# A change to a kernel

A Trainium2 kernel in raw Bass. Each change is traced through the code before it is run; then its result is given, and at the end why.

## The inputs

From the reference program:

~~~python
D_MODEL = 1024
BATCH = 1
SEQ = 256
DEPTH = 2
CHUNK = 64
N_MIXERS = 2
CONV_WIDTH = 31
HGRN_EXPAND = 128
HGRN_HEADS = D_MODEL // HGRN_EXPAND
HEAD_K = HGRN_EXPAND
HEAD_V = D_MODEL // HGRN_HEADS
FFN_DIM = 2816
N_EXPERTS = 8
TOP_K = 2
EXPERT_DIM = 3584
N_EVEN = (DEPTH + 1) // 2
N_ODD = DEPTH // 2
EPS = 1e-6
kernel_name = "hybrid_conformer_hgrn2_moe_trunk"
_drawn_inputs = setup_inputs
def setup_inputs(seed: int = 0) -> dict:
    key = jax.random.key(seed)
    ks = jax.random.split(key, 24)
    d, f32 = D_MODEL, jnp.float32
    def nrm(k, shape, fan_in, scale=1.0):
        return jax.random.normal(k, shape, f32) * (scale * fan_in ** -0.5)
    def gain(k, shape):
        return 1.0 + 0.05 * jax.random.normal(k, shape, f32)
    def bias(k, shape):
        return 0.02 * jax.random.normal(k, shape, f32)
    return {
        "x": jax.random.normal(ks[0], (BATCH, SEQ, d), f32),
        "norm_g": gain(ks[1], (DEPTH, 4, d)),
        "conv_w_in": nrm(ks[2], (N_EVEN, d, 2 * d), d),
        "conv_b_in": bias(ks[3], (N_EVEN, 2 * d)),
        "conv_dw_w": nrm(ks[4], (N_EVEN, CONV_WIDTH, d), CONV_WIDTH),
        "conv_dw_b": bias(ks[5], (N_EVEN, d)),
        "conv_ln_g": gain(ks[6], (N_EVEN, d)),
        "conv_ln_b": bias(ks[7], (N_EVEN, d)),
        "conv_w_out": nrm(ks[8], (N_EVEN, d, d), d),
        "conv_b_out": bias(ks[9], (N_EVEN, d)),
        "hgrn_w_in": nrm(ks[10], (N_ODD, d, 4 * d), d),
        "hgrn_lower_bounds": 0.5 * jax.random.normal(ks[11], (DEPTH, d), f32),
        "hgrn_norm_g": gain(ks[12], (N_ODD, HEAD_V)),
        "hgrn_w_out": nrm(ks[13], (N_ODD, d, d), d),
        "ffn_w_gu": nrm(ks[14], (N_EVEN, d, 2 * FFN_DIM), d),
        "ffn_w_down": nrm(ks[15], (N_EVEN, FFN_DIM, d), FFN_DIM),
        "moe_router": nrm(ks[16], (N_ODD, d, N_EXPERTS), d),
        "moe_w_gu": nrm(ks[17], (N_ODD, N_EXPERTS, d, 2 * EXPERT_DIM), d),
        "moe_w_down": nrm(ks[18], (N_ODD, N_EXPERTS, EXPERT_DIM, d), EXPERT_DIM),
    }
def setup_inputs(seed=0):
    import zlib
    import numpy as np
    out = dict(_drawn_inputs(seed))
    spreads = {}
    factors = {}
    for name, (base, spread) in spreads.items():
        noise = np.random.default_rng([zlib.crc32(name.encode()), seed]).standard_normal(out[name].shape)
        drawn = base * np.exp(spread * noise) if base else spread * noise
        out[name] = __import__('jax').numpy.asarray(drawn.astype(out[name].dtype))
    for name, factor in factors.items():
        out[name] = (out[name] * factor).astype(out[name].dtype)
    return out
~~~

## The kernel

This version passes the check below. Parts that the changes do not touch are left out, as marked.

~~~python
from contextlib import ExitStack
import concourse.bass as bass
from concourse import mybir
F32 = mybir.dt.float32
F32R = mybir.dt.float32r
I32 = mybir.dt.int32
U32 = mybir.dt.uint32
ACT = mybir.ActivationFunctionType
ALU = mybir.AluOpType
AX = mybir.AxisListType
P = 128
EPS = 1e-6
BANK = 512
PIECE = 2048
SCATTER_BANKS = (3, 4, 7, 2)
RAW_RING = 6
SPLIT_RING = 3
def trunk(nc, x, norm_g, conv_w_in, conv_b_in, conv_dw_w, conv_dw_b, conv_ln_g, conv_ln_b,
          conv_w_out, conv_b_out, hgrn_w_in, hgrn_lower_bounds, hgrn_norm_g, hgrn_w_out,
          ffn_w_gu, ffn_w_down, moe_router, moe_w_gu, moe_w_down, out):
    _, S, D = x.shape
    TT = S // P
    KT = D // P
    W = conv_dw_w.shape[1]
    FFN = ffn_w_down.shape[1]
    E = moe_router.shape[2]
    ED = moe_w_down.shape[2]
    HEADS = D // P
    HB = HEADS * TT
    FFN_CHUNK = 256
    FFN_STEPS = FFN // FFN_CHUNK
    MOE_CHUNK = 512
    MOE_STEPS = ED // MOE_CHUNK
# ... lines 34 to 36 left out
    CONV_IN = 0
    CONV_OUT = CONV_IN + 2 * D * KT * P // (P * PIECE)
    FFN0 = CONV_OUT + D * D // (P * PIECE)
    HGRN_QF = FFN0 + 3 * FFN_STEPS
    HGRN_VG = HGRN_QF + 2 * D * D // (P * PIECE)
    HGRN_OUT = HGRN_VG + 2 * D * D // (P * PIECE)
    MOE = HGRN_OUT + D * D // (P * PIECE)
    EXPERT_PIECES = 6 * MOE_STEPS
    EXPERT_TURNS = EXPERT_PIECES // RAW_RING
    with ExitStack() as ctx:
        def sb(name, shape, dt=F32):
            return ctx.enter_context(nc.sbuf_tensor(name, shape, dt))
        def sem(name):
            return ctx.enter_context(nc.semaphore(name))
        raw = sb("raw", [P, RAW_RING, PIECE])
        w_hi = sb("w_hi", [P, SPLIT_RING, PIECE], F32R)
        w_lo = sb("w_lo", [P, SPLIT_RING, PIECE], F32R)
        xt_hi = sb("xt_hi", [P, KT, S], F32R)
        xt_lo = sb("xt_lo", [P, KT, S], F32R)
# ... lines 56 to 58 left out
        row = sb("row", [P, 2, D])
        scratch = sb("scratch", [P, 17408])
        cols = sb("cols", [P, 376])
        ident = sb("ident", [P, P])
        ones = sb("ones", [P, P])
        before = sb("before", [P, P])
# ... lines 65 to 67 left out
        ssq = sb("ssq", [P, TT])
        var = sb("var", [P, HB])
        root = sb("root", [P, HB])
        rstd = sb("rstd", [P, HB])
        newton = sb("newton", [P, 2, HB])
# ... lines 73 to 89 left out
        eps = sb("eps", [P, 1])
        tick = sb("tick", [P, 1])
# ... lines 92 to 100 left out
        tok = Cut.take(TT * D).rearrange("p (t d) -> p t d", t=TT)
        junk = Cut.take(TT * D)
        Cut.at = 3 * TT * D
        biased = Cut.take(TT * D).rearrange("p (t d) -> p t d", t=TT)
# ... lines 105 to 126 left out
        ho = hq.rearrange("p (t d) -> p t d", t=TT)
        hsq = hk
        Cut.at = 0
        mx = Cut.take(TT * D).rearrange("p (t d) -> p t d", t=TT)
        Cut.take(TT * D)
        Cut.take(1024)
        acc = Cut.take(TT * D).rearrange("p (t d) -> p t d", t=TT)
# ... lines 134 to 138 left out
        psum = ctx.enter_context(nc.psum_tensor("psum", [P, 8, BANK], F32))
        LBD = hgrn_lower_bounds.shape[0]
        NG = 0
        B_IN = NG + 8 * KT
        DW_B = B_IN + 2 * KT
        LN_G = DW_B + KT
        LN_B = LN_G + KT
# ... lines 146 to 151 left out
        def tap_col(w, k):
            a, b = divmod(w, HALF_W)
# ... lines 154 to 164 stand in the diff
        row_used = [sem(f"row_used{i}") for i in range(2)]
        consts_ready = sem("consts_ready")
# ... lines 167 to 172 left out
        squares_ready = sem("squares_ready")
        gained = sem("gained")
        tile_done = sem("tile_done")
# ... lines 176 to 178 left out
        root_ready = sem("root_ready")
        normed = sem("normed")
        turned = sem("turned")
        turn_hi = sem("turn_hi")
        turn_lo = sem("turn_lo")
        source_ready = sem("source_ready")
        residual_ready = sem("residual_ready")
# ... lines 186 to 195 left out
        conv_lo = sem("conv_lo")
# ... lines 197 to 243 left out
        out_stored = sem("out_stored")
        block = ctx.enter_context(nc.Block())
        def bank(i, n=1):
            return psum[:, i:i + n, :].rearrange("p b c -> p (b c)")
        @block.sync
        def _(sp):
            def load(p, parts, turns=0):
                if p >= RAW_RING:
                    sp.wait_ge(lo_ready, turns * RAW_RING + (p - RAW_RING + 1))
                for dst, src in parts:
                    sp.dma_start(dst, src).then_inc(raw_loaded[p % RAW_RING], 32 // len(parts))
            def by_channel(p, w, k0, c0, c1=None):
                r = w.rearrange("(k p) n -> p k n", p=P)[:, k0:k0 + 4, :]
                d = raw[:, p % RAW_RING, :].rearrange("p (k n) -> p k n", k=4)
                if c1 is None:
                    return [(d, r[:, :, bass.ds(c0, 512)])]
                return [(d[:, :, 0:256], r[:, :, bass.ds(c0, 256)]), (d[:, :, 256:512], r[:, :, bass.ds(c1, 256)])]
# ... lines 261 to 267 stand in the diff
                (DW_B, LN_G, conv_dw_b.rearrange("l (k c) -> (l k) c", c=P)),
                (LN_G, LN_B, conv_ln_g.rearrange("l (k c) -> (l k) c", c=P)),
# ... lines 270 to 272 left out
            for a, b, src in first_group:
                sp.dma_start(prow[a:b, 0, :], src).then_inc(rows_loaded, 16)
# ... lines 275 to 323 left out
            sp.wait_ge(tables_ready, 1)
            jobs = sp.value_load(jobs_n[0:1, 0:1], min_val=E, max_val=JOBS)
# ... lines 326 to 334 stand in the diff
            nc.gpsimd.memset(ones[:], 1.0).then_inc(consts_ready, 1)
            nc.gpsimd.iota(slot_i[:], pattern=[[1, P]], base=0, channel_multiplier=0)
# ... lines 337 to 355 left out
        def _(pe):
            mm = nc.tensor.matmul
            def wait_hi(p, turns=0):
# ... lines 359 to 374 stand in the diff
                    wv = part[:, p % SPLIT_RING, :].rearrange("p (k n) -> p k n", k=4)
                    for kk in range(4):
                        for b in range(4):
                            for rhs in rhss:
                                first = kh == 0 and kk == 0 and b % 2 == 0 and part is w_hi and rhs is xt_hi
                                last = mm(psum[:, banks + b // 2, (b % 2) * S:(b % 2 + 1) * S],
                                          wv[:, kk, b * P:(b + 1) * P], rhs[:, 4 * kh + kk, :],
# ... lines 382 to 415 stand in the diff
            pe.wait_ge(rows_loaded, 8 * 16)
            n = (W - HALF_W) * KT
            nc.tensor.transpose(psum[:, 4, 0:ROWS0], prow[0:ROWS0, 0, :], ident[0:ROWS0, 0:ROWS0])
            nc.tensor.transpose(psum[:, 4, P:P + HALF_W * KT], prow[0:HALF_W * KT, 1, :],
                                ident[0:HALF_W * KT, 0:HALF_W * KT])
            nc.tensor.transpose(psum[:, 4, P + HALF_W * KT:P + HALF_W * KT + n], prow[0:n, 2, :],
                                ident[0:n, 0:n]).then_inc(cols_turned, 1)
# ... lines 423 to 429 left out
            def channel_sum(k):
                if k in PE_CONV:
                    pe.wait_ge(tensor_conv_done, PE_CONV.index(k) + 1)
# ... lines 433 to 445 stand in the diff
            conv_taps(1)
            for k in range(4):
                channel_sum(k)
            conv_taps(2)
            for k in range(4, KT):
                last = channel_sum(k)
            last.then_inc(mean_sum, 1)
            for k in range(KT):
# ... lines 454 to 463 stand in the diff
                    for t in range(TT):
                        last = nc.tensor.transpose(psum[:, 2, k * S + t * P:k * S + (t + 1) * P],
                                                   hid[:, t * 256 + k * P:t * 256 + (k + 1) * P], ident[:])
                last.then_inc(ffn_turned, 1)
            def ffn_hidden(k, t):
                return ht_hi[:, k * S + t * P:k * S + (t + 1) * P], ht_lo[:, k * S + t * P:k * S + (t + 1) * P]
# ... lines 470 to 483 stand in the diff
                for j in range(2):
# ... lines 485 to 493 stand in the diff
                for kh in range(2):
                    channel_out(HGRN_QF + 2 * c + kh, kh, 2 * (c % 2))
            def scores(n):
# ... lines 497 to 500 left out
                for b in range(HEADS if n == len(LEVELS) + 1 else HB):
# ... lines 502 to 513 left out
                    last = mm(out_b, keys, queries, start=True, stop=True)
                last.then_inc(level_scores, 1)
            pe.wait_ge(k_ready, 4)
            pe.wait_ge(q_ready, 4)
            for n in range(8):
# ... lines 519 to 525 stand in the diff
            scores(len(LEVELS) + 1)
            pe.wait_ge(level_taken, len(LEVELS) + 2)
            pe.wait_ge(vg_out, 4)
            for t in range(TT):
                for hd in range(HEADS):
                    o = psum[:, 4 + 2 * t + hd // 4, (hd % 4) * P:(hd % 4 + 1) * P]
                    b = (hd * TT + t) * P
                    if t:
                        mm(o, s_cross[:, hd * P:(hd + 1) * P], hv[:, hd * P:(hd + 1) * P], start=True, stop=False)
# ... lines 535 to 548 stand in the diff
                        last = mm(psum[:, 7, t * E:(t + 1) * E], a[:, k, t * P:(t + 1) * P], b[:, k, :],
                                  start=i == 0 and k == 0, stop=i == 2 and k == KT - 1)
            last.then_inc(logits_done, 1)
# ... lines 552 to 559 left out
            def moe_turn(n):
                pe.wait_ge(moe_hid, n + 2)
                for k in range(4):
                    last = nc.tensor.transpose(psum[:, 2, k * P:(k + 1) * P], hid[:, k * P:(k + 1) * P], ident[:])
                last.then_inc(moe_turned, 1)
            def slot_hidden(k0):
                return lambda k, t: (ht_hi[:, (k0 + k) * P:(k0 + k + 1) * P],
                                     ht_lo[:, (k0 + k) * P:(k0 + k + 1) * P])
# ... lines 568 to 580 stand in the diff
                    for t in range(TT):
                        last = mm(psum[:, 3 + k // 4, (k % 4) * P:(k % 4 + 1) * P], mx[:, t, k * P:(k + 1) * P],
                                  pick[:, t, :], start=t == 0, stop=t == TT - 1)
                    if k % 4 == 3:
                        last.then_inc(gathered, 1)
            def scatter(j):
                pe.wait_ge(y_ready, j + 1)
                pe.wait_ge(pick_t_ready, j + 1)
                for t in range(TT):
                    for half in range(2):
                        mm(psum[:, SCATTER_BANKS[2 * t + half], :], pick_t[:, t * P:(t + 1) * P],
                           ysb[:, half * BANK:(half + 1) * BANK], start=True, stop=True).then_inc(scattered, 1)
            gather(0)
            with pe.Fori(0, jobs) as j:
# ... lines 595 to 604 stand in the diff
                last.then_inc(pick_turned, 1)
                moe_step(j * MOE_STEPS, turns, True)
                with pe.Fori(1, MOE_STEPS - 1) as c:
                    moe_step(j * MOE_STEPS + c, turns + c)
                n = j * MOE_STEPS + (MOE_STEPS - 1)
                moe_turn(n)
# ... lines 611 to 617 stand in the diff
        def _(act):
            fn = nc.scalar.activation
            warmed = [0]
            def hi(p, turns=0):
                act.wait_ge(raw_loaded[p % RAW_RING], turns * 32 + 32 * (p // RAW_RING + 1))
                if p >= SPLIT_RING:
                    act.wait_ge(piece_used, turns * RAW_RING + (p - SPLIT_RING + 1))
                fn(w_hi[:, p % SPLIT_RING, :], raw[:, p % RAW_RING, :], ACT.Copy).then_inc(hi_ready, 1)
            def load_table(func):
                fn(warm[:, warmed[0]:warmed[0] + 1], ones[:, 0:1], func)
# ... lines 628 to 670 stand in the diff
                for w in taps:
# ... lines 672 to 674 left out
                    fn(diag[:, w, :], ident[:], ACT.Copy, scale=cols[:, col:col + 1]).then_inc(diag_ready, 1)
            def gate_sigmoid(c):
# ... lines 677 to 679 left out
                for b in range(2):
                    k = 2 * c + b
                    fn(conv_sig[:, 2 * (c % 2) + b, :], psum[:, 2 * (c % 2) + 1, b * S:(b + 1) * S], ACT.Sigmoid,
                       bias=cols[:, B_IN + KT + k:B_IN + KT + k + 1]).then_inc(glu_sig, 1)
            def take_conv(i):
                k = PE_CONV[i]
                act.wait_ge(diag_used, W * (i + 1))
                fn(conv_y[:, k, :], psum[:, 6 + i % 2, 0:S], ACT.Identity,
                   bias=cols[:, DW_B + k:DW_B + k + 1]).then_inc(tensor_conv_done, 1)
# ... lines 689 to 715 left out
            for k in range(KT):
                act.wait_ge(conv_scaled, k + 1)
                fn(conv_sq[:, k, :], conv_y[:, k, :], ACT.Silu, scale=cols[:, LN_G + k:LN_G + k + 1],
                   bias=cols[:, LN_B + k:LN_B + k + 1]).then_inc(conv_act, 1)
                if k % 2:
                    act.wait_ge(conv_act, k + 1)
                    fn(xt_hi[:, k - 1:k + 1, :], conv_sq[:, k - 1:k + 1, :], ACT.Copy).then_inc(conv_hi, 1)
# ... lines 723 to 732 stand in the diff
            def ffn_act(c, p):
                fn(act_sb.rearrange("p (t n) -> p t n", t=TT), psum[:, 0:TT, 0:FFN_CHUNK], ACT.Silu).then_inc(
                    ffn_silu, 1)
            def ffn_round(c):
                act.wait_ge(ffn_turned, c + 1)
                fn(ht_hi[:], bank(2), ACT.Copy).then_inc(ffn_ht_hi, 1)
# ... lines 739 to 752 left out
            hi(HGRN_QF)
# ... lines 754 to 762 stand in the diff
            for c in range(4):
                used(HGRN_QF + 2 * c + 1)
                fn(hk[:, c * 512:(c + 1) * 512], bank(2 * (c % 2) + 1), ACT.Sigmoid).then_inc(qf_sig, 1)
                fn(hq[:, c * 512:(c + 1) * 512], bank(2 * (c % 2)), ACT.Sigmoid).then_inc(qf_sig, 1)
# ... lines 767 to 791 left out
            fn(hog, hog, ACT.Silu).then_inc(og_ready, 1)
            for t in range(TT):
                act.wait_ge(o_proj, t + 1)
                fn(hsq[:, t * D:(t + 1) * D], bank(4 + 2 * t, 2), ACT.Square).then_inc(o_squared, 1)
            load_table(ACT.Sqrt)
            for t in range(TT):
# ... lines 798 to 811 stand in the diff
            jobs = act.value_load(jobs_n[0:1, 0:1], min_val=E, max_val=JOBS)
            def moe_act(n, p, turns):
                act.wait_ge(piece_used, turns * RAW_RING + (p + 1))
                act.wait_ge(moe_hid, n + 1)
                fn(act_sb, bank(0), ACT.Silu).then_inc(moe_silu, 1)
# ... lines 817 to 837 left out
            with act.Fori(0, jobs) as j:
# ... lines 839 to 852 left out
                for p in range(2):
                    hi(MOE + 4 + p, turns + (MOE_STEPS - 1))
                moe_round(n + (MOE_STEPS - 1))
# ... lines 856 to 862 stand in the diff
            steps = [0]
            def step(ins):
                steps[0] += 1
                ins.then_inc(dve_step, 1)
                dve.wait_ge(dve_step, steps[0])
            def lo(p, turns=0):
                dve.wait_ge(hi_ready, turns * RAW_RING + (p + 1))
                v.tensor_tensor(w_lo[:, p % SPLIT_RING, :], raw[:, p % RAW_RING, :],
                                w_hi[:, p % SPLIT_RING, :].bitcast(F32), ALU.subtract).then_inc(lo_ready, 1)
            def inverse_root(r, va, ro, nw):
                step(v.reciprocal(ro, ro))
# ... lines 874 to 925 stand in the diff
            UNROLL = 6
            def glu(c):
                for b in range(2):
                    k = 2 * c + b
                    dve.wait_ge(glu_sig, k + 1)
                    ins = v.scalar_tensor_tensor(
# ... lines 932 to 984 left out
            for k in range(KT):
                v.scalar_tensor_tensor(out=conv_y[:, k, :], in0=conv_y[:, k, :], scalar=-0.5, in1=conv_r,
                                       op0=ALU.mult, op1=ALU.mult).then_inc(conv_scaled, 1)
            for n in range(4):
                dve.wait_ge(conv_hi, n + 1)
                pair = slice(2 * n, 2 * n + 2)
                v.tensor_tensor(xt_lo[:, pair, :], conv_sq[:, pair, :], xt_hi[:, pair, :].bitcast(F32),
                                ALU.subtract).then_inc(conv_lo, 1)
            lo(CONV_OUT + 3)
# ... lines 994 to 1014 stand in the diff
            step(v.tensor_tensor(lb_c[:, 0, :], lb_t[:, 3, :], lb_t[:, 5, :], ALU.mult))
            step(v.tensor_scalar(lb_c[:, 1, :], lb_c[:, 0, :], -1.0, 1.0, ALU.mult, ALU.add))
# ... lines 1017 to 1042 left out
            lo(HGRN_QF - 1)
            ffn_mult(FFN_STEPS - 1)
# ... lines 1045 to 1053 stand in the diff
                part = slice(c * 512, (c + 1) * 512)
                dve.wait_ge(qf_sig, 2 * c + 1)
                for k in (2 * c, 2 * c + 1):
                    one = slice(k * S, (k + 1) * S)
                    ins = v.tensor_scalar(lev[0][:, one], hk[:, one], lb_c[:, 1, k:k + 1], lb_c[:, 0, k:k + 1],
# ... lines 1059 to 1133 left out
            for t in range(TT):
                one = slice(t * HEADS, (t + 1) * HEADS)
# ... lines 1136 to 1140 left out
            for t in range(TT):
                one = slice(t * HEADS, (t + 1) * HEADS)
# ... lines 1143 to 1145 left out
                inverse_root(rstd[:, one], var[:, one], root[:, one], newton[:, 0, one])
                scale = rstd[:, one].rearrange("p (b a) -> p b a", a=1).to_broadcast([P, HEADS, P])
# ... lines 1148 to 1163 stand in the diff
            v.tensor_tensor(router_lo[:], router[:], router_hi[:].bitcast(F32), ALU.subtract).then_inc(router_split, 1)
# ... lines 1165 to 1171 stand in the diff
                step(v.max(top[:, t, :], logits[:, t, :]))
                step(v.max_index(top_i[:, t, :], top[:, t, :], logits[:, t, :]))
            step(v.tensor_copy(top_f[:], top_i[:]))
            v.tensor_tensor(weight[:, 0, :], top[:, :, 1], top[:, :, 0], ALU.subtract).then_inc(gate_arg, 1)
# ... lines 1176 to 1242 left out
            with dve.Fori(0, jobs) as j:
# ... lines 1244 to 1256 left out
                moe_rest(n + (MOE_STEPS - 1))
                gather_rest(j + 1)
# ... lines 1259 to 1265 stand in the diff
def kernel(**inputs):
    import numpy as np
# ... lines 1268 to 1279 left out
~~~

## The check

Each version is built for the chip and then run in the instruction-level simulator with its race detector on. The run must end, and the outputs must be finite and agree with the reference within bounds. A version can fail by a data race, a semaphore race, a deadlock, NaN or inf, wrong values, a read of memory that it has not written, or a refusal by the build. The simulator fills memory that was never written with NaN and refuses most reads of bytes that still belong to an earlier tile. The race detector takes semaphore waits and drains, with what follows from them, as order. Queue order serves between TensorE's matmuls and transposes, except in the row-tile case below; on another engine it does not order a compute instruction's write after an earlier compute instruction's read, whatever the distance. It also counts as data races, when nothing orders them, two engines on one PSUM bank and 32-partition quadrant, reads included; two matmuls from different row tiles of one tiling mode into one bank and quadrant; and two Pool instructions in which different Q7 cores both read or both write the same 16 partitions, the cores being counted from each operand's start partition. A wait on an engine's compute instruction covers its earlier compute instructions. Most reads of SBUF or PSUM bytes last written under another tensor's name are refused, padding included.

## Change 1, to the kernel above

~~~diff
--- before.py
+++ after.py
@@ -154,11 +154,15 @@
             return TAPS + a * (HALF_W * KT) + b * KT + k
         def group_bank(n):
             return 4 + 2 * (n % 2)
+        def norm_no(n, t, pre):
+            if n < 0:
+                return t
+            return TT + 2 * TT * n + (t if n == 3 else 2 * t + pre)
         raw_loaded = [sem(f"raw_loaded{i}") for i in range(RAW_RING)]
         hi_ready = sem("hi_ready")
         lo_ready = sem("lo_ready")
         piece_used = sem("piece_used")
-        x_loaded = sem("x_loaded")
+        x_loaded = [sem(f"x_loaded{t}") for t in range(TT)]
         rows_loaded = sem("rows_loaded")
         small_loaded = sem("small_loaded")
         row_loaded = [sem(f"row_loaded{i}") for i in range(2)]
@@ -261,7 +265,8 @@
             def by_row(p, w, r0):
                 d = raw[:, p % RAW_RING, :].rearrange("p (k n) -> p k n", k=2)
                 return [(d, w[bass.ds(r0, 2 * P), :].rearrange("(k p) n -> p k n", p=P))]
-            sp.dma_start(h[:], x[0].rearrange("(t p) d -> p t d", p=P)).then_inc(x_loaded, 16)
+            for t in range(TT):
+                sp.dma_start(h[:, t, :], x[0, t * P:(t + 1) * P, :]).then_inc(x_loaded[t], 16)
             first_group = [
                 (0, B_IN, norm_g.rearrange("l n (k c) -> (l n k) c", c=P)),
                 (B_IN, DW_B, conv_b_in.rearrange("l (k c) -> (l k) c", c=P)),
@@ -326,9 +331,10 @@
             with sp.If(jobs > E):
                 with sp.Fori(0, E) as e:
                     expert(e, (e + E) * EXPERT_TURNS)
-            sp.wait_ge(residual_ready, 4 * TT)
-            sp.dma_start(out[0].rearrange("(t p) d -> p t d", p=P), h[:]).then_inc(out_stored, 16)
-            sp.wait_ge(out_stored, 16)
+            for t in range(TT):
+                sp.wait_ge(residual_ready, 3 * TT + t + 1)
+                sp.dma_start(out[0, t * P:(t + 1) * P, :], h[:, t, :]).then_inc(out_stored, 16)
+            sp.wait_ge(out_stored, TT * 16)
         @block.gpsimd
         def _(pool):
             nc.gpsimd.memset(eps[:], EPS)
@@ -359,16 +365,15 @@
                 pe.wait_ge(hi_ready, turns * RAW_RING + (p + 1))
             def wait_lo(p, turns=0):
                 pe.wait_ge(lo_ready, turns * RAW_RING + (p + 1))
-            def turn(n, src):
-                for t in range(TT):
-                    pe.wait_ge(normed, TT * n + t + 1)
-                    for k in range(KT):
-                        last = nc.tensor.transpose(psum[:, k // 2, (k % 2) * S + t * P:(k % 2) * S + (t + 1) * P],
-                                                   src[:, t, k * P:(k + 1) * P], ident[:])
-                        if k % 2 and t:
-                            last.then_inc(turned, 1)
-            def half_turned(n, kh):
-                pe.wait_ge(turn_lo, 4 * n + 2 * kh + 2)
+            def turn(n, t, src):
+                pe.wait_ge(normed, TT * n + t + 1)
+                for k in range(KT):
+                    last = nc.tensor.transpose(psum[:, 2 * t + k // 4, (k % 4) * P:(k % 4 + 1) * P],
+                                               src[:, t, k * P:(k + 1) * P], ident[:])
+                    if k % 4 == 3:
+                        last.then_inc(turned, 1)
+            def tile_turned(n, t):
+                pe.wait_ge(turn_lo, 4 * n + 2 * t + 2)
             def channel_out(p, kh, banks):
                 for part, rhss in ((w_hi, (xt_hi, xt_lo)), (w_lo, (xt_hi,))):
                     (wait_hi if part is w_hi else wait_lo)(p)
@@ -382,34 +387,38 @@
                                           start=first, stop=kh == 1 and kk == 3 and part is w_lo,
                                           skip_group_check=True)
                 last.then_inc(piece_used, 1)
-            def token_cols(p, kh, banks, tiles, turns=0):
+            def token_cols(p, kh, banks, tiles, turns=0, signal=piece_used):
                 for part, lhss in ((w_hi, (xt_hi, xt_lo)), (w_lo, (xt_hi,))):
                     (wait_hi if part is w_hi else wait_lo)(p, turns)
                     wv = part[:, p % SPLIT_RING, :].rearrange("p (k n) -> p k n", k=4)
                     for kk in range(4):
-                        for t in range(tiles):
+                        for t in tiles:
                             for lhs in lhss:
                                 last = mm(psum[:, banks[t], :], lhs[:, 4 * kh + kk, t * P:(t + 1) * P], wv[:, kk, :],
                                           start=kh == 0 and kk == 0 and part is w_hi and lhs is xt_hi,
                                           stop=kh == 1 and kk == 3 and part is w_lo)
-                last.then_inc(piece_used, 1)
-            def token_rows(p, operands, banks, tiles, first, final, turns=0):
-                split = final and tiles == 2
-                for group in ((0,), (1,)) if split else (range(tiles),):
-                    for part in (w_hi, w_lo):
-                        (wait_hi if part is w_hi else wait_lo)(p, turns)
-                        wv = part[:, p % SPLIT_RING, :].rearrange("p (k n) -> p k n", k=2)
-                        for kk in range(2):
-                            for t in group:
-                                for i, lhs in enumerate(operands(kk, t)[:2 if part is w_hi else 1]):
-                                    for half in range(2):
-                                        last = mm(psum[:, banks + 2 * t + half, :], lhs,
-                                                  wv[:, kk, half * BANK:(half + 1) * BANK],
-                                                  start=first and kk == 0 and part is w_hi and i == 0,
-                                                  stop=final and kk == 1 and part is w_lo)
-                    if split and 0 in group:
-                        last.then_inc(tile_done, 1)
-                last.then_inc(piece_used, 1)
+                if signal is not None:
+                    last.then_inc(signal, 1)
+            def token_rows(p, operands, banks, tiles, first, final, turns=0, signal=piece_used):
+                for part in (w_hi, w_lo):
+                    (wait_hi if part is w_hi else wait_lo)(p, turns)
+                    wv = part[:, p % SPLIT_RING, :].rearrange("p (k n) -> p k n", k=2)
+                    for kk in range(2):
+                        for t in tiles:
+                            for i, lhs in enumerate(operands(kk, t)[:2 if part is w_hi else 1]):
+                                for half in range(2):
+                                    last = mm(psum[:, banks + 2 * t + half, :], lhs,
+                                              wv[:, kk, half * BANK:(half + 1) * BANK],
+                                              start=first and kk == 0 and part is w_hi and i == 0,
+                                              stop=final and kk == 1 and part is w_lo)
+                if signal is not None:
+                    last.then_inc(signal, 1)
+            both = tuple(range(TT))
+            def last_rows(p0, n0, count):
+                for t in both:
+                    for n in range(count):
+                        done = piece_used if t else (tile_done if n == count - 1 else None)
+                        token_rows(p0 + n0 + n, from_xt(2 * (n0 + n)), 4, (t,), False, n == count - 1, signal=done)
             def from_xt(k0):
                 return lambda k, t: (xt_hi[:, k0 + k, t * P:(t + 1) * P], xt_lo[:, k0 + k, t * P:(t + 1) * P])
             pe.wait_ge(consts_ready, 4)
@@ -433,13 +442,14 @@
                 else:
                     pe.wait_ge(conv_done, DVE_CONV.index(k) + 1)
                 return mm(psum[:, 4, 0:S], ones[:], conv_y[:, k, :], start=k == 0, stop=k == KT - 1)
-            turn(0, tok)
+            for t in both:
+                turn(0, t, tok)
             for c in range(4):
                 if c >= 2:
                     pe.wait_ge(glu_out, c - 1)
                 for kh in range(2):
                     if c == 0:
-                        half_turned(0, 1)
+                        tile_turned(0, 1)
                     channel_out(CONV_IN + 2 * c + kh, kh, 2 * (c % 2))
                 if c == 2:
                     conv_taps(0)
@@ -454,10 +464,11 @@
                 pe.wait_ge(conv_squared, k + 1)
                 last = mm(psum[:, 5, 0:S], ones[:], conv_sq[:, k, :], start=k == 0, stop=k == KT - 1)
             last.then_inc(var_sum, 1)
-            for n in range(4):
+            for n in range(2):
                 pe.wait_ge(conv_lo, n + 1)
-                token_rows(CONV_OUT + n, from_xt(2 * n), 4, TT, n == 0, n == 3)
-            turn(1, tok)
+                token_rows(CONV_OUT + n, from_xt(2 * n), 4, both, n == 0, False)
+            pe.wait_ge(conv_lo, 4)
+            last_rows(CONV_OUT, 2, 2)
             def ffn_turn(c):
                 pe.wait_ge(ffn_hid, c + 1)
                 for k in range(2):
@@ -470,14 +481,19 @@
             def ffn_step(j, c, i, opens=False):
                 p = FFN0 + 2 + 3 * j
                 pe.wait_ge(ffn_hid, c + 1)
-                token_cols(p, 0, (0, 1), TT, i)
+                token_cols(p, 0, (0, 1), both, i)
                 ffn_turn(c)
-                token_cols(p + 1, 1, (0, 1), TT, i)
+                token_cols(p + 1, 1, (0, 1), both, i)
                 pe.wait_ge(ffn_ht_lo, c + 1)
-                token_rows(p + 2, ffn_hidden, 4, TT, opens, False, i)
-            half_turned(1, 1)
+                token_rows(p + 2, ffn_hidden, 4, both, opens, False, i)
+            turn(1, 0, tok)
+            tile_turned(1, 0)
+            token_cols(FFN0, 0, (0, 1), (0,), signal=None)
+            turn(1, 1, tok)
+            token_cols(FFN0 + 1, 1, (0, 1), (0,), signal=None)
+            tile_turned(1, 1)
             for kh in range(2):
-                token_cols(FFN0 + kh, kh, (0, 1), TT)
+                token_cols(FFN0 + kh, kh, (0, 1), (1,))
             for j in range(2):
                 ffn_step(j, j, 0, j == 0)
             with pe.Fori(1, FFN_STEPS // 2) as i:
@@ -485,9 +501,11 @@
                     ffn_step(j, i * 2 + j, i)
             ffn_turn(FFN_STEPS - 1)
             pe.wait_ge(ffn_ht_lo, FFN_STEPS)
-            token_rows(HGRN_QF - 1, ffn_hidden, 4, TT, False, True)
-            turn(2, tok)
-            half_turned(2, 1)
+            for t in both:
+                token_rows(HGRN_QF - 1, ffn_hidden, 4, (t,), False, True, signal=piece_used if t else tile_done)
+            for t in both:
+                turn(2, t, tok)
+            tile_turned(2, 1)
             for c in range(4):
                 if c >= 2:
                     pe.wait_ge(q_ready, c - 1)
@@ -519,7 +537,7 @@
                 c, kh = divmod(n, 2)
                 if c >= 2:
                     pe.wait_ge(vg_out, c - 1)
-                token_cols(HGRN_VG + n, kh, (2 * (c % 2), 2 * (c % 2) + 1), TT)
+                token_cols(HGRN_VG + n, kh, (2 * (c % 2), 2 * (c % 2) + 1), both)
                 if n:
                     scores(n - 1)
             scores(len(LEVELS))
@@ -535,14 +553,20 @@
                     last = mm(o, s_same[:, b:b + P], hv[:, t * D + hd * P:t * D + (hd + 1) * P],
                               start=t == 0, stop=True)
                 last.then_inc(o_proj, 1)
-            turn(3, ho)
-            for n in range(4):
-                half_turned(3, n // 2)
-                token_rows(HGRN_OUT + n, from_xt(2 * n), 4, TT, n == 0, n == 3)
-            turn(4, mx)
-            half_turned(4, 1)
+            turn(3, 0, ho)
+            tile_turned(3, 0)
+            token_rows(HGRN_OUT, from_xt(0), 4, (0,), True, False, signal=None)
+            turn(3, 1, ho)
+            token_rows(HGRN_OUT + 1, from_xt(2), 4, (0,), False, False, signal=None)
+            tile_turned(3, 1)
+            for n in range(2):
+                token_rows(HGRN_OUT + n, from_xt(2 * n), 4, (1,), n == 0, False)
+            last_rows(HGRN_OUT, 2, 2)
+            for t in both:
+                turn(4, t, mx)
             pe.wait_ge(router_split, 1)
-            for t in range(TT):
+            for t in both:
+                tile_turned(4, t)
                 ops = ((xt_hi, router_hi), (xt_lo, router_hi), (xt_hi, router_lo))
                 for i, (a, b) in enumerate(ops):
                     for k in range(KT):
@@ -568,13 +592,13 @@
             def moe_step(n, turns, opens=False):
                 pe.wait_ge(moe_silu, n + 1)
                 for kh in range(2):
-                    token_cols(MOE + 4 + kh, kh, (0,), 1, turns)
+                    token_cols(MOE + 4 + kh, kh, (0,), (0,), turns)
                 moe_turn(n)
                 for kh in range(2):
-                    token_cols(MOE + 6 + kh, kh, (1,), 1, turns)
+                    token_cols(MOE + 6 + kh, kh, (1,), (0,), turns)
                 pe.wait_ge(moe_ht_lo, n + 1)
                 for kk in range(2):
-                    token_rows(MOE + 8 + kk, slot_hidden(2 * kk), 5, 1, opens and kk == 0, False, turns)
+                    token_rows(MOE + 8 + kk, slot_hidden(2 * kk), 5, (0,), opens and kk == 0, False, turns)
             def gather(j):
                 pe.wait_ge(pick_ready, j + 1)
                 for k in range(KT):
@@ -595,10 +619,10 @@
                 turns = j * EXPERT_TURNS
                 pe.wait_ge(xg_lo, j * 2 + 2)
                 for kh in range(2):
-                    token_cols(MOE + kh, kh, (0,), 1, turns)
+                    token_cols(MOE + kh, kh, (0,), (0,), turns)
                 scatter(j)
                 for kh in range(2):
-                    token_cols(MOE + 2 + kh, kh, (1,), 1, turns)
+                    token_cols(MOE + 2 + kh, kh, (1,), (0,), turns)
                 pe.wait_ge(acc_added, j * 4 + 5)
                 for t in range(TT):
                     last = nc.tensor.transpose(psum[:, 7, t * P:(t + 1) * P], pick[:, t, :], ident[:])
@@ -611,7 +635,7 @@
                 gather(j + 1)
                 pe.wait_ge(moe_ht_lo, n + 1)
                 for kk in range(2):
-                    token_rows(MOE + 4 + kk, slot_hidden(2 * kk), 5, 1, False, kk == 1, turns + (MOE_STEPS - 1))
+                    token_rows(MOE + 4 + kk, slot_hidden(2 * kk), 5, (0,), False, kk == 1, turns + (MOE_STEPS - 1))
             pe.wait_ge(xg_lo, jobs * 2 + 2)
             scatter(jobs)
         @block.scalar
@@ -628,43 +652,45 @@
                 warmed[0] += 1
             def squares(t, src):
                 fn(junk[:, t * D:(t + 1) * D], src, ACT.Square, accum_out=ssq[:, t:t + 1]).then_inc(squares_ready, 1)
-            def row_root(count):
-                act.wait_ge(squares_ready, TT * (count + 1))
-                fn(root[:, 0:TT], ssq[:], ACT.Sqrt, scale=1.0 / D, bias=eps[:]).then_inc(root_ready, 1)
-            def post_root(n, source, count):
+            def row_root(n, t, pre):
+                act.wait_ge(squares_ready, norm_no(n, t, pre) + 1)
+                fn(root[:, t:t + 1], ssq[:, t:t + 1], ACT.Sqrt, scale=1.0 / D, bias=eps[:]).then_inc(root_ready, 1)
+            def norm_roots(n, source):
                 for t in range(TT):
                     if n == 0:
                         act.wait_ge(source_ready, t + 1)
                     elif n < 3:
                         act.wait_ge(tile_done, n + 1) if t == 0 else used((0, HGRN_QF - 1, MOE - 1)[n])
                     squares(t, source(t))
-                row_root(count)
-            def pre_root(n, count):
-                for t in range(TT):
-                    act.wait_ge(residual_ready, TT * n + t + 1)
-                    squares(t, h[:, t, :])
-                row_root(count)
-            def turn_hi_part(n, gain):
-                for b in range(4):
-                    act.wait_ge(turned, 4 * n + b + 1)
+                    row_root(n, t, 0)
+                    if n < 3:
+                        act.wait_ge(residual_ready, TT * n + t + 1)
+                        squares(t, h[:, t, :])
+                        row_root(n, t, 1)
+            def turn_hi_part(n, t, gain):
+                for kh in range(2):
+                    act.wait_ge(turned, 4 * n + 2 * t + kh + 1)
+                    tokens = slice(t * P, (t + 1) * P)
                     if gain is None:
-                        fn(xt_hi[:, 2 * b:2 * b + 2, :], bank(b).rearrange("p (k s) -> p k s", k=2),
-                           ACT.Copy).then_inc(turn_hi, 2)
+                        fn(xt_hi[:, 4 * kh:4 * kh + 4, tokens], bank(2 * t + kh).rearrange("p (k s) -> p k s", k=4),
+                           ACT.Copy).then_inc(turn_hi, 4)
                     else:
-                        for k in (2 * b, 2 * b + 1):
-                            fn(xt_hi[:, k, :], psum[:, b, (k % 2) * S:(k % 2 + 1) * S], ACT.Copy,
+                        for k in range(4 * kh, 4 * kh + 4):
+                            fn(xt_hi[:, k, tokens], psum[:, 2 * t + kh, (k % 4) * P:(k % 4 + 1) * P], ACT.Copy,
                                scale=cols[:, gain + k:gain + k + 1]).then_inc(turn_hi, 1)
             def used(p):
                 act.wait_ge(piece_used, p + 1)
             act.wait_ge(consts_ready, 4)
             load_table(ACT.Sqrt)
-            act.wait_ge(x_loaded, 16)
-            for t in range(TT):
+            for t in range(TT):
+                act.wait_ge(x_loaded[t], 16)
                 squares(t, h[:, t, :])
-            row_root(0)
+                row_root(-1, t, 1)
+            hi(0)
             act.wait_ge(cols_ready, 1)
-            turn_hi_part(0, NG)
-            for p in range(3):
+            for t in range(TT):
+                turn_hi_part(0, t, NG)
+            for p in range(1, 3):
                 hi(p)
             load_table(ACT.Sigmoid)
             def build_diag(i, taps=range(W)):
@@ -723,10 +749,10 @@
             hi(CONV_OUT + 3)
             hi(FFN0)
             load_table(ACT.Sqrt)
-            post_root(0, lambda t: biased[:, t, :], 1)
-            pre_root(0, 2)
-            turn_hi_part(1, NG + 2 * KT)
+            norm_roots(0, lambda t: biased[:, t, :])
+            turn_hi_part(1, 0, NG + 2 * KT)
             hi(FFN0 + 1)
+            turn_hi_part(1, 1, NG + 2 * KT)
             act.wait_ge(lb_arg, 1)
             fn(lb_t[:, 2:4, :], lb_t[:, 0:2, :], ACT.Exp).then_inc(lb_exp, 1)
             load_table(ACT.Silu)
@@ -754,9 +780,9 @@
             ffn_round(FFN_STEPS - 1)
             hi(HGRN_QF + 1)
             load_table(ACT.Sqrt)
-            post_root(1, lambda t: bank(4 + 2 * t, 2), 3)
-            pre_root(1, 4)
-            turn_hi_part(2, NG + 4 * KT)
+            norm_roots(1, lambda t: bank(4 + 2 * t, 2))
+            for t in range(TT):
+                turn_hi_part(2, t, NG + 4 * KT)
             load_table(ACT.Sigmoid)
             hi(HGRN_QF + 2)
             hi(HGRN_QF + 3)
@@ -798,14 +824,15 @@
                 act.wait_ge(variance_ready, 2 + t)
                 one = slice(t * HEADS, (t + 1) * HEADS)
                 fn(root[:, one], var[:, one], ACT.Sqrt).then_inc(head_root, 1)
-            turn_hi_part(3, None)
+            for t in range(TT):
+                turn_hi_part(3, t, None)
             hi(HGRN_OUT + 3)
             load_table(ACT.Sqrt)
-            post_root(2, lambda t: bank(4 + 2 * t, 2), 5)
-            pre_root(2, 6)
+            norm_roots(2, lambda t: bank(4 + 2 * t, 2))
             act.wait_ge(small_loaded, 16)
             fn(router_hi[:], router[:], ACT.Copy).then_inc(router_hi_ready, 1)
-            turn_hi_part(4, None)
+            for t in range(TT):
+                turn_hi_part(4, t, None)
             act.wait_ge(gate_arg, 1)
             fn(weight[:, 1, :], weight[:, 0, :], ACT.Exp).then_inc(gate_exp, 1)
             act.wait_ge(tables_ready, 1)
@@ -856,7 +883,7 @@
                 gather_round(j + 1)
             take_output(jobs)
             act.wait_ge(moe_done, 1)
-            post_root(3, lambda t: acc[:, t, :], 7)
+            norm_roots(3, lambda t: acc[:, t, :])
         @block.vector
         def _(dve):
             v = nc.vector
@@ -874,52 +901,52 @@
                 step(v.tensor_tensor(nw, ro, ro, ALU.mult))
                 step(v.tensor_tensor(nw, nw, va, ALU.mult))
                 step(v.scalar_tensor_tensor(out=r, in0=nw, scalar=-3.0, in1=ro, op0=ALU.add, op1=ALU.mult))
-            def row_variance(count):
-                dve.wait_ge(squares_ready, TT * (count + 1))
-                step(v.tensor_scalar(var[:, 0:TT], ssq[:], 1.0 / D, EPS, ALU.mult, ALU.add))
-            def row_factor(count):
-                dve.wait_ge(root_ready, count + 1)
-                inverse_root(rstd[:, 0:TT], var[:, 0:TT], root[:, 0:TT], newton[:, 0, 0:TT])
-            def pre_norm(count):
-                row_variance(count)
-                row_factor(count)
-                for t in range(TT):
-                    v.tensor_scalar(tok[:, t, :], h[:, t, :], rstd[:, t:t + 1], -0.5, ALU.mult,
-                                    ALU.mult).then_inc(normed, 1)
-            def post_norm(src, n, count):
+            def row_factor(n, t, pre):
+                one = slice(t, t + 1)
+                dve.wait_ge(squares_ready, norm_no(n, t, pre) + 1)
+                step(v.tensor_scalar(var[:, one], ssq[:, one], 1.0 / D, EPS, ALU.mult, ALU.add))
+                dve.wait_ge(root_ready, norm_no(n, t, pre) + 1)
+                inverse_root(rstd[:, one], var[:, one], root[:, one], newton[:, 0, one])
+            def pre_norm(n, t):
+                row_factor(n, t, 1)
+                v.tensor_scalar(tok[:, t, :], h[:, t, :], rstd[:, t:t + 1], -0.5, ALU.mult, ALU.mult).then_inc(
+                    normed, 1)
+            def post_norm(n, t, src):
                 dve.wait_ge(row_loaded[1], 16 * (n + 1))
-                for t in range(TT):
-                    dve.wait_ge(squares_ready, TT * count + t + 1)
-                    v.scalar_tensor_tensor(out=tok[:, t, :], in0=src(t), scalar=-0.5, in1=row[:, 1, :],
-                                           op0=ALU.mult, op1=ALU.mult).then_inc(gained, 1)
-                row_variance(count)
-                row_factor(count)
-                for t in range(TT):
-                    dve.wait_ge(gained, TT * n + t + 1)
-                    v.scalar_tensor_tensor(out=h[:, t, :], in0=tok[:, t, :], scalar=rstd[:, t:t + 1],
-                                           in1=h[:, t, :], op0=ALU.mult, op1=ALU.add).then_inc(residual_ready, 1)
-                v.memset(tick[:], 0.0).then_inc(row_used[1], 1)
-                dve.wait_ge(residual_ready, TT * (n + 1))
-            def turn_lo_part(n, gain):
-                for b in range(4):
+                dve.wait_ge(squares_ready, norm_no(n, t, 0) + 1)
+                v.scalar_tensor_tensor(out=tok[:, t, :], in0=src, scalar=-0.5, in1=row[:, 1, :],
+                                       op0=ALU.mult, op1=ALU.mult).then_inc(gained, 1)
+                row_factor(n, t, 0)
+                dve.wait_ge(gained, TT * n + t + 1)
+                v.scalar_tensor_tensor(out=h[:, t, :], in0=tok[:, t, :], scalar=rstd[:, t:t + 1],
+                                       in1=h[:, t, :], op0=ALU.mult, op1=ALU.add).then_inc(residual_ready, 1)
+                if t == TT - 1:
+                    v.memset(tick[:], 0.0).then_inc(row_used[1], 1)
+                dve.wait_ge(residual_ready, TT * n + t + 1)
+            def turn_lo_part(n, t, gain):
+                tokens = slice(t * P, (t + 1) * P)
+                for kh in range(2):
+                    dve.wait_ge(turn_hi, 4 * (4 * n + 2 * t + kh + 1))
+                    four = slice(4 * kh, 4 * kh + 4)
                     if gain is None:
-                        dve.wait_ge(turn_hi, KT * n + 2 * b + 2)
-                        v.tensor_tensor(xt_lo[:, 2 * b:2 * b + 2, :], bank(b).rearrange("p (k s) -> p k s", k=2),
-                                        xt_hi[:, 2 * b:2 * b + 2, :].bitcast(F32), ALU.subtract).then_inc(turn_lo, 1)
+                        ins = v.tensor_tensor(xt_lo[:, four, tokens],
+                                              bank(2 * t + kh).rearrange("p (k s) -> p k s", k=4),
+                                              xt_hi[:, four, tokens].bitcast(F32), ALU.subtract)
                     else:
-                        dve.wait_ge(turn_hi, KT * n + 2 * b + 2)
-                        for k in (2 * b, 2 * b + 1):
+                        for k in range(4 * kh, 4 * kh + 4):
                             ins = v.scalar_tensor_tensor(
-                                out=xt_lo[:, k, :], in0=psum[:, b, (k % 2) * S:(k % 2 + 1) * S],
-                                scalar=cols[:, gain + k:gain + k + 1], in1=xt_hi[:, k, :].bitcast(F32),
+                                out=xt_lo[:, k, tokens], in0=psum[:, 2 * t + kh, (k % 4) * P:(k % 4 + 1) * P],
+                                scalar=cols[:, gain + k:gain + k + 1], in1=xt_hi[:, k, tokens].bitcast(F32),
                                 op0=ALU.mult, op1=ALU.subtract)
-                        ins.then_inc(turn_lo, 1)
-            pre_norm(0)
+                    ins.then_inc(turn_lo, 1)
+            for t in range(TT):
+                pre_norm(-1, t)
             dve.wait_ge(cols_turned, 1)
             v.tensor_copy(cols[:, 0:ROWS0], psum[:, 4, 0:ROWS0])
             v.tensor_copy(cols[:, TAPS:TAPS + W * KT], psum[:, 4, P:P + W * KT]).then_inc(cols_ready, 1)
             dve.wait_ge(cols_ready, 1)
-            turn_lo_part(0, NG)
+            for t in range(TT):
+                turn_lo_part(0, t, NG)
             for p in range(3):
                 lo(p)
             step(v.memset(conv_u[:, :, 0:W - 1], 0.0))
@@ -994,21 +1021,20 @@
             lo(FFN0)
             dve.wait_ge(row_loaded[0], 16)
             for t in range(TT):
-                if t == 0:
-                    dve.wait_ge(tile_done, 1)
-                else:
-                    dve.wait_ge(piece_used, CONV_OUT + 4)
+                dve.wait_ge(tile_done, 1) if t == 0 else dve.wait_ge(piece_used, CONV_OUT + 4)
                 v.tensor_tensor(biased[:, t, :], bank(4 + 2 * t, 2), row[:, 0, :], ALU.add).then_inc(source_ready, 1)
-            dve.wait_ge(source_ready, TT)
-            v.memset(tick[:], 0.0).then_inc(row_used[0], 1)
-            post_norm(lambda t: biased[:, t, :], 0, 1)
-            pre_norm(2)
-            turn_lo_part(1, NG + 2 * KT)
+                dve.wait_ge(source_ready, t + 1)
+                if t:
+                    v.memset(tick[:], 0.0).then_inc(row_used[0], 1)
+                post_norm(0, t, biased[:, t, :])
+                pre_norm(0, t)
+            turn_lo_part(1, 0, NG + 2 * KT)
+            lo(FFN0 + 1)
+            turn_lo_part(1, 1, NG + 2 * KT)
             b0, b1 = cols[:, LB:LB + KT], cols[:, LB + KT:LB + 2 * KT]
             step(v.tensor_tensor(lb_t[:, 4, :], b0, b1, ALU.max))
             v.tensor_tensor(lb_t[:, 0, :], b0, lb_t[:, 4, :], ALU.subtract)
             v.tensor_tensor(lb_t[:, 1, :], b1, lb_t[:, 4, :], ALU.subtract).then_inc(lb_arg, 1)
-            lo(FFN0 + 1)
             dve.wait_ge(lb_exp, 1)
             step(v.tensor_tensor(lb_t[:, 4, :], lb_t[:, 2, :], lb_t[:, 3, :], ALU.add))
             step(v.reciprocal(lb_t[:, 5, :], lb_t[:, 4, :]))
@@ -1045,9 +1071,11 @@
             lo(HGRN_QF)
             ffn_rest(FFN_STEPS - 1)
             lo(HGRN_QF + 1)
-            post_norm(lambda t: bank(4 + 2 * t, 2), 1, 3)
-            pre_norm(4)
-            turn_lo_part(2, NG + 4 * KT)
+            for t in range(TT):
+                post_norm(1, t, bank(4 + 2 * t, 2))
+                pre_norm(1, t)
+            for t in range(TT):
+                turn_lo_part(2, t, NG + 4 * KT)
             lo(HGRN_QF + 2)
             lo(HGRN_QF + 3)
             for c in range(4):
@@ -1148,16 +1176,16 @@
                 step(v.tensor_tensor(hq[:, cut].rearrange(by_head, b=HEADS),
                                      bank(4 + 2 * t, 2).rearrange(by_head, b=HEADS), scale, ALU.mult))
                 v.tensor_tensor(hq[:, cut], hq[:, cut], hog[:, cut], ALU.mult).then_inc(normed, 1)
-            for p in (HGRN_OUT + 1, HGRN_OUT + 2):
-                lo(p)
-            turn_lo_part(3, None)
+            turn_lo_part(3, 0, None)
+            lo(HGRN_OUT + 1)
+            turn_lo_part(3, 1, None)
+            lo(HGRN_OUT + 2)
             lo(HGRN_OUT + 3)
-            post_norm(lambda t: bank(4 + 2 * t, 2), 2, 5)
-            row_variance(6)
-            row_factor(6)
-            step(v.tensor_scalar(rstd[:, 0:TT], rstd[:, 0:TT], -0.5, None, ALU.mult))
             dve.wait_ge(row_loaded[0], 48)
             for t in range(TT):
+                post_norm(2, t, bank(4 + 2 * t, 2))
+                row_factor(2, t, 1)
+                step(v.tensor_scalar(rstd[:, t:t + 1], rstd[:, t:t + 1], -0.5, None, ALU.mult))
                 v.scalar_tensor_tensor(out=mx[:, t, :], in0=h[:, t, :], scalar=rstd[:, t:t + 1],
                                        in1=row[:, 0, :], op0=ALU.mult, op1=ALU.mult).then_inc(normed, 1)
             dve.wait_ge(router_hi_ready, 1)
@@ -1165,7 +1193,8 @@
             v.memset(acc[:, :, :], 0.0).then_inc(acc_added, 1)
             v.memset(tick[:], 0.0).then_inc(moe_hid, 1)
             v.memset(pick_t, 0.0).then_inc(pick_t_ready, 1)
-            turn_lo_part(4, None)
+            for t in range(TT):
+                turn_lo_part(4, t, None)
             dve.wait_ge(logits_done, 1)
             step(v.tensor_copy(logits[:], psum[:, 7, 0:TT * E].rearrange("p (t e) -> p t e", t=TT)))
             for t in range(TT):
@@ -1259,7 +1288,8 @@
             add_output(jobs)
             v.memset(tick[:], 0.0).then_inc(moe_done, 1)
             dve.wait_ge(moe_done, 1)
-            post_norm(lambda t: acc[:, t, :], 3, 7)
+            for t in range(TT):
+                post_norm(3, t, acc[:, t, :])
 _INS = ["x", "norm_g", "conv_w_in", "conv_b_in", "conv_dw_w", "conv_dw_b", "conv_ln_g", "conv_ln_b", "conv_w_out",
         "conv_b_out", "hgrn_w_in", "hgrn_lower_bounds", "hgrn_norm_g", "hgrn_w_out", "ffn_w_gu", "ffn_w_down",
         "moe_router", "moe_w_gu", "moe_w_down"]
~~~

### Trace

1. Hunks in order.
   - Helpers: `norm_no`, and `x_loaded` becomes two semaphores.
   - SP: two loads of `h`, two stores to `out`.
   - PE helpers: `turn(n, t, src)` uses banks `2 * t + k // 4`. `tile_turned` replaces `half_turned`. `token_cols` and `token_rows` take a tuple of tiles and a `signal`. `last_rows` is new.
   - PE body: conv output, FFN entry, HGRN output and router go per tile; MoE calls pass `(0,)`.
   - Act: `row_root`, `norm_roots` and `turn_hi_part` per tile (`ssq`, `root`, `junk`, `xt_hi`); `hi(0)` moves earlier.
   - DVE: `row_factor`, `pre_norm`, `post_norm` and `turn_lo_part` per tile (`var`, `rstd`, `newton`, `tok`, `h`, `xt_lo`, `mx`). Some `lo` calls move, and so does the wait on `row_loaded[0]` at 48.

2. Numbering. `norm_no(-1, t, 1)` gives 0, 1. n=0 gives 2 to 5 in the order t0 post, t0 pre, t1 post, t1 pre. n=1 gives 6 to 9, n=2 gives 10 to 13, n=3 gives 14, 15. Act issues `squares` and `row_root` in exactly that order, one increment each, 16 in all. DVE waits for `norm_no + 1` on both semaphores, in the same order. The last waits, 15 and 16, are reachable.

3. Loads and stores. Act waits `x_loaded[t]` at 16 before `squares(t, h[:, t, :])`, and DVE's read of `h` follows `squares_ready`. The two DMAs no longer share a semaphore. The stores wait for 7 and 8 on `residual_ready`, which reaches 4·2 = 8 at t=1 of n=3. Store 0 reads `h[:, 0, :]` while DVE writes `h[:, 1, :]`: disjoint. `out_stored` is only waited at its full 32, so a partial mix of the two stores cannot satisfy it.

4. Does Act overwrite `ssq[:, t]`, `junk` or `root` too soon when the pre square follows the post square? Between them stands `act.wait_ge(residual_ready, TT * n + t + 1)`. That increment comes after DVE's stepped read of `ssq` and after its `root_ready` wait, which covers Act's own Sqrt. Every `inverse_root` step is waited, so the in-place reciprocal on `root` is over as well. The next norm comes after a `turned` wait, which follows `normed` and so all of DVE's earlier work. These are closed.

5. DVE hazards, t=0 of n=0. `tok[:, 0, :]` is written and `gained` waited, then the residual update reads it along with `rstd`. `residual_ready` ≥ 1 is waited before `pre_norm` rewrites `rstd[:, 0:1]` and `tok[:, 0, :]`. t=1 touches other columns. The unwaited `normed` read of `rstd` and `h` meets its next writer only after `turn_lo_part`, whose wait on `turn_hi` descends from `normed` through PE and Act. At n=2, `mx` shares scratch offset 0 with `tok`; `mx[:, t, :]` is written only after the residual wait. Ordered.

6. Row release. `row_used[1]` fires only at t=1, after both `gained` waits; `row_used[0]` fires after `source_ready` 2. Both readers are complete by then.

7. Transpose counts. Each `turn` increments `turned` at k=3 and k=7, so four per n. `turn_hi` rises 4 per half-tile in either branch, 16 per n, and DVE waits `4 * (4 * n + 2 * t + kh + 1)`. For n=1, t=1, kh=0 that is 28: 16 from n=0, 8 from tile 0, 4 from this one. `turn_lo` rises one per half-tile, so `tile_turned(1, 0)` = 6 and `tile_turned(1, 1)` = 8. Two engines never read one bank together, because DVE's wait needs all of Act's reads of that bank.

8. Operands. `xt_hi[:, 4 * kh:4 * kh + 4, tokens]` is four runs of 128 with step S, and the bank view is 4×128; shapes agree. Partitions stay in dim 0, and later dims stay in the row, as the Trainium skill's SBUF page requires. The DVE instruction has one PSUM tensor, within the PSUM page's limit. `bitcast` keeps four bytes per element.

9. Conv output. CONV_OUT=8, FFN0=12. Pieces 8 and 9 run on both tiles. Then tile 0 takes 10 and 11 with no piece signal and raises `tile_done`; tile 1 takes 10 and 11 and raises `piece_used` twice. Can tile 0 starve? `hi(11)` needs `piece_used` 9 and `hi(12)` needs 10, both already there. Slot 1, holding piece 10, is refilled by `hi(13)` only after `piece_used` 11, which is tile 1's pass over piece 10. Tile 1 writes banks 6 and 7 while DVE reads 4 and 5. No deadlock or early refill.

10. FFN entry. PE runs turn(1,0) into banks 0, 1; FFN0 on tile 0 into bank 0; turn(1,1) into banks 2, 3; FFN0+1 on tile 0; then both pieces on tile 1 into bank 1. Bank 0 is free after `tile_turned(1, 0)`. Act goes tile 0, `hi(13)`, tile 1; DVE goes tile 0, `lo(13)`, tile 1. PE needs `lo(13)` only after turn(1,1), and turn(1,1) needs `normed` 4, which DVE issued before any `turn_lo_part(1, ...)`. Slot 0 with piece 12 is held until `piece_used` 13, raised in the tile 1 loop. `hi(14)` needs only 12. `xt` columns 128 to 255 are rewritten while PE reads 0 to 127. Progress holds and starts stay in separate banks.

11. FFN end. The last piece runs on tile 0 (`tile_done` 2), then tile 1 (`piece_used`). Act reads 4 and 5 on the first, 6 and 7 on the second; DVE reads them after `squares_ready`. PE then writes only banks 0 to 3.

12. HGRN output. Tile 0 of the first piece writes banks 4 and 5 after `tile_turned(3, 0)`. Is DVE still reading them as `bank(4 + 2 * t, 2)`? That read was stepped before `normed` 7, and the whole hq loop precedes `turn_lo_part(3, 0)`. HGRN_OUT+1 needs `lo(HGRN_OUT + 1)`, placed between the two `turn_lo_part` calls, with no dependence on that matmul. Act's `hi(HGRN_OUT + 3)` needs `piece_used` HGRN_OUT+1, raised in the tile 1 loop once `tile_turned(3, 1)` is met; Act has finished both `turn_hi_part` calls by then. The cycle does not close. `tile_done` reaches 3, the value awaited for n=2.

13. Router and MoE. turn(4,0) may run while DVE reads 6 and 7, but it writes 0 and 1. Bank 7 takes logits only after turn(4,1), hence after `normed` 10. Tile 1's `start` clears bits of a finished tile 0 group. `(0,)` gives the same MoE instructions as the count 1 did, since the old split needed two tiles.

14. Two moved waits. `hi(0)` needs only raw piece 0, which SP loads without waiting on the ring. `row_loaded[0]` at 48 is now awaited before `post_norm(2)`. If GpSimd placed the third load of row 0 behind something released by `row_used[1]` = 3, this would hang. GpSimd's order of row loads is left out. All `lo` calls through HGRN_OUT+3 precede the wait, so ring loads up to MOE+5 cannot block it. No printed line puts such a wait first.

15. Balance. Counters, bank splits and slot reuse all close. The riskiest new access is tile 0's early use of banks and weight slots at FFN entry, closed by `tile_turned(1, 0)` and by withholding `piece_used` until tile 1. What remains is the unprinted order behind the wait for 48. The forecast is a pass.

Verdict before the run: it passes the check (chance of passing: 87 in 100).

### Result

The version passed the check.

## Why change 1 passed

A near version failed with a semaphore race:

~~~text
SemaphoreRace: Activation (I-3240) waits for semaphore $109 x_loaded >= 16, which can be met by SP (I-52) (incremented it to 16) and also by SP (I-53) (incremented it to 32): on hardware the wait may pass after either.
~~~

From that version to this one:

~~~diff
--- before.py
+++ after.py
@@ -163,5 +163,5 @@
         lo_ready = sem("lo_ready")
         piece_used = sem("piece_used")
-        x_loaded = sem("x_loaded")
+        x_loaded = [sem(f"x_loaded{t}") for t in range(TT)]
         rows_loaded = sem("rows_loaded")
         small_loaded = sem("small_loaded")
@@ -267,5 +267,5 @@
                 return [(d, w[bass.ds(r0, 2 * P), :].rearrange("(k p) n -> p k n", p=P))]
             for t in range(TT):
-                sp.dma_start(h[:, t, :], x[0, t * P:(t + 1) * P, :]).then_inc(x_loaded, 16)
+                sp.dma_start(h[:, t, :], x[0, t * P:(t + 1) * P, :]).then_inc(x_loaded[t], 16)
             first_group = [
                 (0, B_IN, norm_g.rearrange("l n (k c) -> (l n k) c", c=P)),
@@ -684,5 +684,5 @@
             load_table(ACT.Sqrt)
             for t in range(TT):
-                act.wait_ge(x_loaded, 16 * (t + 1))
+                act.wait_ge(x_loaded[t], 16)
                 squares(t, h[:, t, :])
                 row_root(-1, t, 1)
~~~

The place most easily broken is the split load of `h`. Two transfers now fill the two halves, and Act must square half 0 before half 1 need be there. The lines that keep it right are `sp.dma_start(h[:, t, :], x[0, t * P:(t + 1) * P, :]).then_inc(x_loaded[t], 16)` and `act.wait_ge(x_loaded[t], 16)`: each wait has one DMA that can meet it.

The near version kept one `x_loaded` and waited for `16 * (t + 1)`. Its message says the wait for 16 "can be met by SP (I-52)" and also by SP (I-53). I-52 and I-53 are likely the loads of halves 0 and 1, and the waiting I-3240 the wait at t=0; the message gives ids, not operands.

The rule comes from the message and from the Trainium skill's DMA page. A DMA's increment of 16 is gathered from engines that finish independently, so two transfers in flight on one semaphore can fill each other's count. At t=0 Act could then square part of `h[:, 0, :]` before it landed. The two stores may share `out_stored`, since only the full `TT * 16` is awaited.

On a chip. No chip run of this version is shown, and a pass in the simulator leaves that open.

The trace in hindsight. The forecast was right. Step 3 decided it: it noted that the loads "no longer share a semaphore" and that `out_stored` is awaited only at its full 32. Recounted: the norm waits end at 15 and 16, `turn_hi` at n=1, t=1, kh=0 is awaited at 28, and `tile_turned(1, 0)` and `tile_turned(1, 1)` await 6 and 8.

Step 14 rested on GpSimd's unprinted row loads; the pass settles, for the simulator, that the earlier wait for 48 does not hang. Step 5 took the offset of `tok` from an unprinted line. Step 15 named the FFN entry as riskiest; the near run puts the weight on the load in step 3.

To carry over. When one DMA is split so that a consumer can start on the first part, check that each partial wait is on a semaphore which only that part's transfer raises, or that every increment the wait does not count is ordered after the wait or after the increments it counts; otherwise a shared semaphore serves only a wait for the full total.
